# A change to a kernel

A Trainium2 kernel in raw Bass. Each change is traced through the code before it is run; then its result is given, and at the end why.

## The inputs

From the reference program:

~~~python
D_MODEL = 1024
BATCH = 1
SEQ = 256
DEPTH = 2
N_META = 16
BLK = 128
PAD = BLK - N_META
ROPE_THETA = 10000.0
EPS = 1e-6
NEG = -1e30
FOX_HEADS = 8
FOX_DH = 64
MLA_HEADS = 8
MLA_NOPE = 64
MLA_ROPE = 32
MLA_V = 64
MLA_QLORA = 384
MLA_KVLORA = 256
SWA_HEADS = 8
SWA_KV_HEADS = 2
SWA_DH = 64
WINDOW = 128
BRANCH_W = 512
N_BRANCH = 3
SPLIT_SIZES = (
    FOX_HEADS * FOX_DH, FOX_HEADS * FOX_DH, FOX_HEADS * FOX_DH, FOX_HEADS, BRANCH_W,
    MLA_QLORA, MLA_KVLORA, MLA_ROPE, BRANCH_W,
    SWA_HEADS * SWA_DH, SWA_KV_HEADS * SWA_DH, SWA_KV_HEADS * SWA_DH, BRANCH_W,
    N_BRANCH * D_MODEL,
)
N_IN = sum(SPLIT_SIZES)
MIX_W = D_MODEL // 4
N_BRANCH_2 = 4
CHUNK = 64
ROPE_BASE = 10000.0
CONV_K = 4
RET_HEADS = 4
RET_DK = MIX_W // RET_HEADS
RET_DV = MIX_W // RET_HEADS
SSD_HEADS = 4
SSD_P = MIX_W // SSD_HEADS
SSD_N = 128
SSD_GROUPS = 2
SSD_CONV_CH = MIX_W + 2 * SSD_GROUPS * SSD_N
GLA_HEADS = 4
GLA_DK = MIX_W // (2 * GLA_HEADS)
GLA_DV = MIX_W // GLA_HEADS
def setup_inputs(seed=0):
    out = dict(first_inputs(seed))
    for name, value in second_inputs(seed + 1).items():
        if name != "x":
            out[name + "_2"] = value
    return out
def setup_inputs(seed=0):
    import zlib
    import numpy as np
    out = dict(_drawn_inputs(seed))
    spreads = {}
    factors = {'norm_g': 3.106,
     'g_cq': 8.0,
     'g_ckv': 6.299,
     'sinks': 5.607,
     'ret_norm_g_2': 20.437,
     'ssd_conv_b_2': 3.099,
     'ssd_norm_g_2': 11.948,
     'gla_b_alpha_2': 3.5,
     'gla_norm_g_2': 21.0,
     'ml_conv_b_2': 7.532,
     'ml_b_i_2': 64.0,
     'ml_norm_g_2': 22.315,
     'final_norm_g_2': 7.742,
     'ffn_norm_g_2': 6.651}
    for name, (base, spread) in spreads.items():
        noise = np.random.default_rng([zlib.crc32(name.encode()), seed]).standard_normal(out[name].shape)
        drawn = base * np.exp(spread * noise) if base else spread * noise
        out[name] = jnp.asarray(drawn.astype(out[name].dtype))
    for name, factor in factors.items():
        out[name] = (out[name] * factor).astype(out[name].dtype)
    return out
~~~

## The kernel

This version passes the check below. Parts that the changes do not touch are left out, as marked.

~~~python
from contextlib import ExitStack
import numpy as np
import concourse.bass as bass
from concourse import mybir
F32 = mybir.dt.float32
F32R = mybir.dt.float32r
U32 = mybir.dt.uint32
ALU = mybir.AluOpType
ACT = mybir.ActivationFunctionType
AX = mybir.AxisListType
P = 128
D = 1024
KT = D // P
DEPTH = 2
META = 16
SEQ = 256
TA = META + SEQ
# ... lines 18 to 22 left out
NHIGH = 2
AHEAD = 4
TT = [(0, META), (META, P), (META + P, P)]
HEADS = 8
LV = [64, 32, 16, 8, 4, 2, 1]
# ... lines 28 to 33 left out
def constants():
# ... lines 35 to 37 left out
        full = np.zeros((P, a.shape[1]), f)
        full[:a.shape[0]] = a
        at = sum(x.shape[1] for x in parts)
# ... lines 41 to 73 left out
    first = sum(x.shape[1] for x in parts)
# ... lines 75 to 82 left out
    put("first", np.tile(np.arange(8, 0, -1, dtype=f), (P, 1)))
# ... lines 84 to 89 left out
def build(nc, a, consts, out, events, moe_on=True):
    ccols, _, c_shared, c_first = constants()
    with ExitStack() as ctx:
# ... lines 93 to 106 left out
        def carve(*shape):
            n = int(np.prod(shape))
            top[0] += n
            first = top[0] - n
# ... lines 111 to 117 left out
        def high_places(*shape):
            _, v = carve_both(*shape)
# ... lines 120 to 123 left out
        h, hl = carve_both(KT, TA)
        at_hh = top[0]
        hf, hh = high_places(KT, TA)
# ... lines 127 to 129 left out
        sq = carve(KT, TA)
        rstd = carve(2, TA)
        eps = carve(1)
# ... lines 133 to 136 left out
        stat = carve(2, 16)
# ... lines 138 to 147 left out
        zs = carve(12, TA)
# ... lines 149 to 151 left out
        qw, kw = carve(HEADS, TA), carve(2, TA)
# ... lines 153 to 160 left out
        T = SEQ
        c_all = sum(n for _, n in ccols.values())
        gates2 = carve(32, T)
        zs2 = carve(8, T)
# ... lines 165 to 192 left out
        x2, h2 = x[:, :, META:TA], h[:, :, 0:T]
# ... lines 194 to 219 left out
        TB = banks[4:6]
        XB = banks[6]
# ... lines 222 to 229 left out
        def sig(name, *key, by=1):
            s = family(name)
            counts[name] += by
            new[(name, *key)] = counts[name]
            value_of[0] = s, counts[name]
            return s, by
        def at(name, *key):
            return family(name), events.get((name, *key), 1)
# ... lines 238 to 241 left out
        chunks = []
        last_use = {}
        splits = []
        tiles = []
        tile_use = {}
        tile_of = {}
        phase_end = []
        def full(eng, *name):
            n = unit[name]
            eng.wait_ge(*at(f"acc_full{n % 2}", *name))
            return ACC[n % 2]
# ... lines 253 to 257 left out
        def evacuated(*name):
            n = unit[name]
            return family(f"acc_free{n % 2}"), n // 2 + 1
        class Steps:
            def __init__(self, eng, own):
                self.eng, self.own, self.last = eng, own, None
            def __call__(self, ins, signal=None):
                s, by = signal or sig(self.own)
                ins.then_inc(s, by)
                self.last = value_of[0]
            def settle(self):
                if self.last:
                    self.eng.wait_ge(*self.last)
        pcol, pcol2, param_dmas = {}, {}, []
# ... lines 272 to 281 left out
        def small(name, src, n, at_=0):
# ... lines 283 to 295 left out
        n1, par1, pcol1 = len(param_dmas), par, pcol
# ... lines 297 to 336 left out
        def scores2(pe, l, i):
# ... lines 338 to 340 left out
            elif l == 0:
                pe.wait_ge(*at("y_ready", 12 * DEPTH - 1))
            lo = 64 * (hd % 2)
# ... lines 344 to 391 left out
        def up_parts(F, m):
            c, (f0, nf) = next((c, s_) for c, s_ in enumerate(STEPS) if s_[0] <= F < s_[0] + s_[1])
            raw = mring[c % 3][:, 2048 * m:2048 * m + KT * nf * P].rearrange("p (k c) -> p k c", k=KT)
# ... lines 395 to 397 left out
        def mlp(pe, l):
# ... lines 399 to 409 left out
            for c, (f0, nf) in enumerate(STEPS):
                for f in range(nf):
                    F = f0 + f
# ... lines 413 to 415 left out
                    high, low = (v[:, 0:2 * KT * P].rearrange("p (m k c) -> p m k c", m=2, k=KT)
                                 for v in (hring_r[F % NHIGH], wring_r[F % NSLOT]))
                    for m in range(2):
                        for k in range(KT):
                            if F == 0 and m == 0:
                                pe.wait_ge(*at("h_ready", ("ffn", l), k))
# ... lines 422 to 428 left out
        def transposes(pe, g):
# ... lines 430 to 432 left out
            if g >= 2:
                pe.wait_ge(*at("pt_act", g - 2))
            c = 0
            p = sm[g % 2]
            for qt, (q0, nq) in enumerate(TT):
                for kt in range(qt + 1):
                    k0, nk = TT[kt]
                    dst = (XB[0:nk, q0:q0 + nq], TB[g % 2][0:nk, q0 - META:q0 - META + nq],
                           TB[g % 2][0:nk, 256:384])[kt]
                    ins = pe.transpose(dst, p[0:nq, c + k0:c + k0 + nk], const("ident", nq)[:, 0:nq])
                c += q0 + nq
            ins.then_inc(*sig("pt_full", g))
        def pv(pe, g):
            kind, hd = g % 24 // 8, g % 8
            pe.wait_ge(*at("pt_act", g))
            pe.wait_ge(*at("pt_dve", g))
            if g % 2 == 0 and g >= 2:
                pe.wait_ge(*at("y_ready", g // 2 - 1))
            v, v0 = ((vf, 64 * hd), (vm, 64 * hd), (vw, 64 * (hd // 4)))[kind]
            o0 = 64 * (hd % 2)
            for nk, t, rhs, q0 in ((META, 0, ptx[g % 2][0:META, :], 0), (P, 1, ptm[g % 2][:, 0:256], META),
                                   (P, 2, ptm[g % 2][:, 256:384], META + P)):
                ins = pe.matmul(OB[o0:o0 + 64, q0:TA], v[0:nk, t, v0:v0 + 64], rhs,
                                start=(t == 0), stop=(t == 2), skip_group_check=True)
            if hd % 2:
# ... lines 458 to 464 stand in the diff
            with eng.Fori(0, n) as p:
                if prologue:
                    prologue(p)
                with eng.Fori(0, EXPERTS) as e:
                    body(p * EXPERTS + e, e, p)
            return n
        def moe_pe(pe, gemm, open_group):
            for t in range(2):
                gemm(("logit", t), [(h2[:, k, t * P:(t + 1) * P], par2[:, pcol2["router"][0] + 8 * k:pcol2["router"][0] + 8 * k + 8])
# ... lines 474 to 486 left out
            pe.wait_ge(*evacuated("total"))
            pe.wait_ge(*evacuated("htok", 1, 1))
# ... lines 489 to 503 left out
            def body(it, e, p):
# ... lines 505 to 518 left out
                for c, (f0, nf) in enumerate(STEPS):
                    pe.wait_ge(family(f"m_w13_{c % 4}"), it * 96 + 32 * (c // 4 + 1))
                    for f in range(nf):
                        F = f0 + f
# ... lines 523 to 543 left out
        def moe_sync(sp):
            def body(it, e, p):
                for c, (f0, nf) in enumerate(STEPS):
                    sp.wait_ge(family("m_slot_free"), it * 12 + c + 1)
                    lo, hi = f0 * P, (f0 + nf) * P
# ... lines 549 to 556 left out
        def moe_act(act):
            A, cp = nc.scalar.activation, nc.scalar.copy
            for t in range(2):
                for c in range(2):
                    b = full(act, "htok", t, c)
                    cp(htok[:, t, 512 * c:512 * c + 512], b[:, :]).then_inc(*free("htok", t, c))
            act.wait_ge(*at("top_diff"))
            A(route[:, 7, 0:2], route[:, 6, 0:2], ACT.Exp).then_inc(*sig("top_exp"))
            def prologue(p):
                for e in range(EXPERTS):
                    act.wait_ge(family("m_gt_full"), p * EXPERTS + e + 1)
                    cp(gt[0:CAP, e, :], (XB, OB)[e % 2][0:CAP, 0:T]).then_inc(family("m_gt"), 1)
            def body(it, e, p):
                for F in range(NF):
                    act.wait_ge(family("m_up"), it * F2 + F + 1)
                    A(hid[F % 2][:, 0:CAP], ACC[F % 2][:, 0:CAP], ACT.Tanh, scale=0.5).then_inc(family("m_tanh"), 1)
                act.wait_ge(family("m_slot_free"), it * 12 + 12 + SLOTS4)
                cp(ye[0:CAP, 0:512], SB[0][0:CAP, :]).then_inc(family("m_ya"), 1)
# ... lines 575 to 667 left out
        fresh = []
        @block.tensor
        def _(pe):
            def open_group(name):
                n = unit[name] = len(unit)
                if n >= 2:
                    old = next(k for k, v in unit.items() if v == n - 2)
                    pe.wait_ge(*evacuated(*old))
                return ACC[n % 2]
            def gemm(name, mms, out, chunk=None):
                bank = open_group(name)
                key = fresh.pop() if fresh else None
                for i, (lhsT, rhs) in enumerate(mms):
                    if key is not None:
                        pe.wait_ge(*at("h_ready", key, i))
                    ins = pe.matmul(out(bank), lhsT, rhs, start=(i == 0), stop=(i == len(mms) - 1))
                ins.then_inc(*sig(f"acc_full{unit[name] % 2}", *name))
                if chunk is not None:
                    last_use[chunk] = (f"acc_full{unit[name] % 2}", *name)
            def chunk(pieces):
                n = len(chunks)
                chunks.append(pieces)
# ... lines 690 to 721 stand in the diff
                last_use[n] = event
                for i in range(first, tile + 1):
# ... lines 724 to 731 stand in the diff
                return [(0, KT, hi - lo, w[l][:, lo:hi].rearrange("(k p) c -> p k c", p=P))]
            def feat(name, ch, w, c0, m, src, n, kt=KT):
                gemm(name, [(w[:, k, c0:c0 + m], src[:, k, 0:n]) for k in range(kt)], lambda b: b[0:m, 0:n], ch)
            pe.wait_ge(*at("tables"))
            pe.wait_ge(*at("x_loaded", 2))
            xs = gates.rearrange("p a b -> p (a b)")
            for j in range(KT):
                bank = open_group(("xt", j))
                for t, (t0, nt) in enumerate(TT):
                    ins = pe.transpose(bank[:, t0:t0 + nt], xs[0:nt, t * D + j * P:t * D + (j + 1) * P],
                                       const("ident", nt)[:, 0:nt])
                ins.then_inc(*sig(f"acc_full{j % 2}", "xt", j))
            def rope2(name):
                pe.wait_ge(*evacuated(*name))
                gemm(("rot", *name), [(const("rot64"), asc[:, rope_no[name] % 2, 0:T])], lambda b: b[:, 0:T])
            def sum_squares(name, key, n):
                bank = open_group(name)
                for k in range(KT):
                    pe.wait_ge(*at("squares", key, k))
# ... lines 751 to 753 left out
            for l in range(DEPTH):
# ... lines 755 to 778 left out
                for j in range(4):
# ... lines 780 to 782 left out
                    if j == 1:
                        if l == 0:
                            pe.wait_ge(*at("tables1"))
                        pe.wait_ge(*evacuated("kr", l))
                        gemm(("krr", l), [(const("rot32", 32), asc[0:32, 3, :])], lambda b: b[0:32, 0:TA])
                        pe.wait_ge(*evacuated("cq", l, 4))
                        gemm(("sscq", l), [(const("ones"), sq[:, k, :]) for k in range(3)], lambda b: b[:, 0:TA])
                        gemm(("ssckv", l), [(const("ones"), sq[:, k, :]) for k in (3, 4)], lambda b: b[:, 0:TA])
                def rope_group(name, m, mat):
                    pe.wait_ge(*evacuated(*name))
# ... lines 793 to 828 left out
                pe.wait_ge(*evacuated("mv", l, 2))
# ... lines 830 to 832 left out
                for i in range(24):
                    g = 24 * l + i
                    kind, hd = i // 8, i % 8
                    q, kk, K = ((qf, kf, 65), (qm, km, 96), (qw, kw, 64))[kind]
# ... lines 837 to 846 left out
                        transposes(pe, g - 1)
                    if i % 2 == 0:
                        ch = split_chunk(win, l, 4520 + 128 * i, 4520 + 128 * i + 256)
                    feat3(("g", l, i), ch, i % 2 * P, P, TA)
                    if i > 0:
# ... lines 852 to 870 stand in the diff
            def tok(name, ch, c0, m):
                for t in range(2):
                    tok3((*name, t), ch, c0, m, t * P, P)
            def norm2(key):
                sum_squares(("ss2", key), key, T)
            win = a["w_in_2"]
            for l in range(DEPTH):
                norm2(("mix", l))
                ch = split_chunk(win, l, 0, 256)
                for j in range(2):
                    feat3(("rq", l, j), ch, j * P, P, T)
                ch = split_chunk(win, l, 256, 512)
                for j in range(2):
                    rope2(("rq", l, j))
                    feat3(("rk", l, j), ch, j * P, P, T)
                tok(("rv", l), split_chunk(win, l, 512, 768), 0, 256)
# ... lines 887 to 913 left out
                pe.wait_ge(*evacuated("ga", l))
# ... lines 915 to 953 left out
                for i in range(12, 16):
                    pv2(pe, l, i)
                gate_units(2)
                pe.wait_ge(*at("o_squares", l))
                for k, (mat, parts_) in enumerate(NORMS):
# ... lines 959 to 974 stand in the diff
                norm2(("ffn", l))
                if l == 0:
                    chunks_before_ffn[0] = len(chunks)
                    fresh.pop()
                    mlp(pe, l)
                elif moe_on:
                    moe_pe(pe, gemm, open_group)
            norm2(("final",))
            fresh.pop()
# ... lines 984 to 991 left out
        def _(sp):
            def ring_chunk(n):
                if n >= NSLOT:
                    sp.wait_ge(*at(*last_use[n - NSLOT]))
                for o, k, c, src in chunks[n]:
                    sp.dma_start(wring[n % NSLOT][:, o:o + k * c].rearrange("p (k c) -> p k c", k=k), src)\
                        .then_inc(*sig(f"w_loaded{n % NSLOT}", n, by=16))
            def mlp_step(c):
# ... lines 1000 to 1002 left out
                lo, hi = f0 * P, (f0 + nf) * P
                for m, w in enumerate((a["ffn_w1_2"], a["ffn_w3_2"])):
                    sp.dma_start(mring[c % 3][:, 2048 * m:2048 * m + KT * nf * P].rearrange("p (k c) -> p k c", k=KT),
                                 w[0][:, lo:hi].rearrange("(k p) c -> p k c", p=P)).then_inc(*sig(f"mlp_w13_{c % 3}", c, by=16))
                sp.dma_start(mring[c % 3][:, 4096:4096 + nf * D].rearrange("p (k c) -> p k c", k=nf),
                             a["ffn_w2_2"][0][lo:hi, :].rearrange("(k p) c -> p k c", p=P))\
                    .then_inc(*sig(f"mlp_w2_{c % 3}", c, by=16))
            xs = gates.rearrange("p a b -> p (a b)")
            sp.dma_start(xs[0:META, 0:D], a["meta_tokens"]).then_inc(*sig("x_loaded", 0, by=16))
            for t in range(2):
                sp.dma_start(xs[:, (t + 1) * D:(t + 2) * D], a["x"][0, t * P:(t + 1) * P, :])\
                    .then_inc(*sig("x_loaded", t + 1, by=16))
            sp.dma_start(cs, consts[:, 0:c_shared]).then_inc(*sig("tables", by=16))
# ... lines 1016 to 1028 left out
            for t in range(2):
                for c in range(2):
                    sp.wait_ge(*evacuated("yt", t, c))
                    sp.dma_start(out[0, t * P:(t + 1) * P, 512 * c:512 * c + 512], ytok[:, t, 512 * c:512 * c + 512])\
                        .then_inc(*sig("out_stored", by=16))
            sp.wait_ge(*at("out_stored"))
        @block.gpsimd
        def _(pool):
            pl = Steps(pool, "pool_own")
            pl(pool.memset(eps[:, :], EPS))
            pl.settle()
            pl(pool.memset(stat[:, :, :], 0.0))
            pl.settle()
            pl(pool.memset(qf[64:65, :, :], 1.0), sig("memory_set"))
            split_no = [0]
            def low_parts(until):
                while split_no[0] < until:
# ... lines 1046 to 1054 stand in the diff
            for l in range(DEPTH):
                low_parts(before_gates[l])
                pool.wait_ge(*at("c_ready", l))
                for hd in range(HEADS):
                    pool.dma_start(kf[64:65, hd, :], tsc[hd:hd + 1, 3, :]).then_inc(*sig("c_moved", l, by=16))
                pool.wait_ge(*at("kr_ready", l))
# ... lines 1061 to 1067 stand in the diff
            pl.settle()
# ... lines 1069 to 1075 stand in the diff
            for F in range(NF):
                pool.wait_ge(*at("up_high", F))
                for m in range(2):
                    _, raw, high, _, low = up_parts(F, m)
                    pl.settle()
                    pl(pool.tensor_tensor(low, raw, high, ALU.subtract), sig("up_split", F) if m else None)
            low_parts(phase_end[2] + AHEAD)
            pool.wait_ge(*at("ffn_done"))
            pl.settle()
            for v in (agla, xbc[:, :, 0:3], mqk[:, :, 0:3], rows):
                pl(pool.memset(v, 0.0), sig("memory_set2", 1) if v is rows else None)
                pl.settle()
            low_parts(phase_end[3])
        @block.scalar
        def _(act):
            A, cp = nc.scalar.activation, nc.scalar.copy
            st = Steps(act, "act_own")
            for i, (dst, src) in enumerate(param_dmas[:n1]):
                act.dma_start(dst, src, allow_slow_non_contiguous=True).then_inc(*sig("params", i, by=16))
            act.dma_start(cs1, consts[:, c_shared:c_first]).then_inc(*sig("tables1", by=16))
            high_no = [0]
            def freed_by(i):
# ... lines 1098 to 1142 stand in the diff
                    for j in range(4):
                        b = full(act, nm, l, j)
                        st(cp(dst[0:64, 2 * j, :], b[0:64, 0:TA]))
                        st(cp(dst[0:64, 2 * j + 1, :], b[64:128, 0:TA]), free(nm, l, j))
                        ahead(nm, l, j)
                for c in range(2):
                    for t, (t0, nt) in enumerate(TT):
                        b = full(act, "fv", l, t, c)
                        st(cp(vf[0:nt, t, 256 * c:256 * c + 256], b[0:nt, 0:256]), free("fv", l, t, c))
                    ahead("fv", l, 2, c)
                act.wait_ge(*evacuated("ff", l))
                st(A(asc[0:8, 0, :], tsc[0:8, 0, :], ACT.Abs))
                st.settle()
                st(A(asc[0:8, 1, :], asc[0:8, 0, :], ACT.Exp, scale=-1.0))
                st.settle()
                st(A(asc[0:8, 2, :], asc[0:8, 1, :], ACT.Ln, bias=1.0), sig("logf_ln", l))
# ... lines 1159 to 1210 left out
                for i in range(24):
# ... lines 1212 to 1214 left out
                    s_ = stat[:, g % 2, :]
                    act.wait_ge(*at("neg_max", g))
                    if kind == 2:
                        st(A(s_[:, 12:15], s_[:, 3:6], ACT.Exp, bias=pc(f"sinks{l}", hd)))
                    c = 0
                    for t, (t0, nt) in enumerate(TT):
                        n = t0 + nt
                        st(A(sm[g % 2][0:nt, c:c + n], sm[g % 2][0:nt, c:c + n], ACT.Exp, scale=sc,
                             bias=s_[0:nt, 3 + t:4 + t], accum_out=s_[0:nt, 6 + t:7 + t]),
                           sig("p_exp", g) if t == 2 else None)
                        c += n
                    if i:
                        pt_copy(g - 1)
# ... lines 1228 to 1244 stand in the diff
                b = full(act, *name)
                act.wait_ge(*at("rope_done", r - 2))
                st.settle()
                st(cp(asc[:, r % 2, 0:T], b[:, 0:T]), free(*name))
                ahead(*name)
            def gate2(l, j):
                b = full(act, "gz", l, j)
                st(A(zs2[:, j, :], b[:, 0:T], ACT.Tanh, scale=0.5), free("gz", l, j) if j >= 6 else sig("gz_tanh", l, j))
                ahead("gz", l, j)
            def copy_unit(dst, name, part, scale=1.0):
                b = full(act, *name)
# ... lines 1256 to 1262 stand in the diff
                act.wait_ge(*at("par2_ready"))
                for nm in ("rq", "rk"):
                    for j in range(2):
                        rope_raw2((nm, l, j))
                for t in range(2):
# ... lines 1268 to 1293 left out
                act.wait_ge(*evacuated("mf", l))
                act.wait_ge(*evacuated("al", l))
# ... lines 1296 to 1319 left out
                for n in range(9):
                    if n < 8:
                        act.wait_ge(*at("level_arg", l, n + 1))
                        st(A(lx[(n + 1) % 2], lx[(n + 1) % 2], ACT.Exp), sig("level_exp", l, n + 1))
                    gate_tanh(GATES_LEVEL[n])
                act.wait_ge(*at("o2_done", l))
                st(A(squ, o2, ACT.Square), sig("o_squares", l))
                gate_tanh(2)
                for k in range(7):
                    name = ("ssm", l, k)
                    b = full(act, *name)
                    st(A(roots[:, k, :], b[:, 0:T], ACT.Sqrt, bias=eps[:, 0:1], scale=1.0 / (256 if k == 2 else 64)),
                       free(*name))
                gate_tanh(3)
                def up_high(F):
                    if F >= NHIGH:
                        act.wait_ge(*at("up1", F - NHIGH))
                    for m in range(2):
# ... lines 1338 to 1348 stand in the diff
                        act.wait_ge(*at("up0", F))
                        if F >= 2:
                            act.wait_ge(*at("hidden", F - 2))
                        else:
                            act.wait_ge(*at("h_ready", ("ffn", l), KT - 1))
                        st(A(hid[F % 2], UB[F % 2][0][:, 0:T], ACT.Tanh, scale=0.5), sig("up_tanh", F))
                        if F + NHIGH < NF:
                            up_high(F + NHIGH)
# ... lines 1357 to 1359 left out
            norm2(("final",), lambda k: at("moe_added"))
            for t in range(2):
                for c in range(2):
                    b = full(act, "yt", t, c)
                    cp(ytok[:, t, 512 * c:512 * c + 512], b[:, :]).then_inc(*free("yt", t, c))
        @block.vector
        def _(dve):
# ... lines 1367 to 1371 left out
                st(V.tensor_copy(x[:, j, :], b[:, 0:TA]), free("xt", j))
            dve.wait_ge(*at("params", n1 - 1))
            dve.wait_ge(*at("tables1"))
            for l in range(DEPTH):
                c = pcol1[f"negsink{l}"][0]
                st(V.tensor_scalar(par1[:, c:c + 8], par1[:, c - 8:c], -1.0, None, ALU.mult))
            def normalise(name, slot, gcol, src, dst, tiles, done, n=TA, d0=0, then=None):
                dve.wait_ge(*evacuated(*name))
                st.settle()
                st(V.reciprocal(rstd[:, slot, 0:n], rstd[:, slot, 0:n]))
                st.settle()
                for i, k in enumerate(tiles):
                    st(V.scalar_tensor_tensor(out=dst[:, k, 0:n - d0], in0=src[:, k, d0:n], scalar=pc(gcol, i),
                                              in1=rstd[:, slot, d0:n], op0=ALU.mult, op1=ALU.mult),
                       done(i) if done else None)
                    if then and i:
# ... lines 1388 to 1393 stand in the diff
            def silu_tile(l, j):
                b = full(dve, "z", l, j)
                dve.wait_ge(*at("z_tanh", l, j))
                st(V.scalar_tensor_tensor(out=zs[:, j, :], in0=zs[:, j, :], scalar=1.0, in1=b[:, 0:TA],
                                          op0=ALU.add, op1=ALU.mult), free("z", l, j))
            for l in range(DEPTH):
                normalise(("ss", l), 0, f"norm_g{l}", x, h, range(KT), lambda k: sig("h_raw", l, k),
                          then=lambda k: low_h(l, k, TA))
# ... lines 1402 to 1450 left out
                def gated(pair):
                    dve.wait_ge(*at("o_full", pair))
# ... lines 1453 to 1455 left out
                for i in range(24):
# ... lines 1457 to 1459 left out
                    s_ = stat[:, g % 2, :]
# ... lines 1461 to 1484 left out
                    if kind == 2:
                        st(V.tensor_tensor(s_[:, 6:9], s_[:, 6:9], s_[:, 12:15], ALU.add))
                        st.settle()
                    st(V.reciprocal(s_[:, 9:12], s_[:, 6:9]))
                    st.settle()
                    c = 0
                    for t, (t0, nt) in enumerate(TT):
                        n = t0 + nt
                        st(V.tensor_scalar(sm[g % 2][0:nt, c:c + n], sm[g % 2][0:nt, c:c + n],
                                           s_[0:nt, 9 + t:10 + t], None, ALU.mult),
                           sig("p_ready", g) if t == 2 else None)
# ... lines 1496 to 1503 stand in the diff
                        if n == 0 and j == 0:
                            dve.wait_ge(*evacuated("g", l, 23))
                        st.settle()
                        dst = sq[:, j, :] if n == 0 else tsc[:, j % 4, :]
                        st(V.scalar_tensor_tensor(out=dst, in0=gates[:, n * 8 + j, :], scalar=1.0, in1=b[:, 0:TA],
                                                  op0=ALU.add, op1=ALU.mult), free("br", l, n, j))
# ... lines 1510 to 1516 stand in the diff
                                              op0=ALU.mult, op1=ALU.add), free("wo", l, j))
            normalise(("ss", DEPTH), 0, "final_g", x, x2, range(KT), lambda k: sig("x2_ready", k), d0=META)
            S3, TS, TTn = V.scalar_tensor_tensor, V.tensor_scalar, V.tensor_tensor
            dve.wait_ge(*at("params2"))
            st.settle()
            for l in range(DEPTH):
                for nm, n in (("ret_g", 2), ("gla_g", 2), ("ml_g", 2), ("d", 2)):
                    c = pcol2[f"{nm}{l}"][0]
                    st(TS(par2[:, c:c + n], par2[:, c:c + n], 0.5, None, ALU.mult),
                       sig("par2_ready") if (l, nm) == (DEPTH - 1, "d") else None)
            def norm2(key, g, out_sig, then=None):
                name = ("ss2", key)
                dve.wait_ge(*evacuated(*name))
                st.settle()
                st(V.reciprocal(rstd[:, 0, 0:T], rstd[:, 0, 0:T]))
                st.settle()
                for k in range(KT):
                    st(S3(out=h2[:, k, :], in0=x2[:, k, :], scalar=pc(g, k), in1=rstd[:, 0, 0:T], op0=ALU.mult,
                          op1=ALU.mult), out_sig(k))
                    if then and k:
                        then(k - 1)
                if then:
                    then(KT - 1)
# ... lines 1540 to 1551 left out
            def conv_sum(l, j):
                src, nm, jj = (xbc[:, j, :], "ssd", j) if j < 6 else (mqk[:, j - 6, :], "ml", j - 6)
                dve.wait_ge(*(evacuated("xbc", l, j) if j < 6 else evacuated("mqk", l, jj)))
# ... lines 1555 to 1566 left out
            def pair_done(l, pair):
                m, p = ORDER2[pair // 2], pair % 2
                dve.wait_ge(*at("o2_full", 8 * l + pair))
                dst = o2[:, 2 * m + p, :]
# ... lines 1571 to 1589 left out
            for l in range(DEPTH):
# ... lines 1591 to 1670 left out
                def level(n):
# ... lines 1672 to 1678 left out
                    s_ = (*LV, P)[n - 1]
# ... lines 1680 to 1710 left out
                st(V.tensor_copy(stat[0:1, 0, 14:15], stat[0:1, 0, 13:14]), sig("o2_done", l))
                for k in range(7):
                    dve.wait_ge(*evacuated("ssm", l, k))
                st(V.reciprocal(roots[:, :, :], roots[:, :, :]))
                st.settle()
                for m, (nm, k0) in enumerate((("ret", 0), ("ssd", 2), ("gla", 3), ("ml", 5))):
                    for p in range(2):
                        j = 2 * m + p
                        k = 2 if m == 1 else k0 + p
                        dst = zs2[:, j, :] if m == 1 else tsc[:, j % 4, 0:T]
                        st.settle()
                        st(S3(out=dst, in0=o2[:, j, :], scalar=pc(f"{nm}_g{l}", p), in1=roots[:, k, :], op0=ALU.mult,
                              op1=ALU.mult), sig("y2_ready", l, m) if m == 1 and p else None)
                        if m != 1:
# ... lines 1725 to 1730 stand in the diff
                        b = full(dve, "br2", l, n, j)
                        if n == 0 and j == 0:
                            dve.wait_ge(*evacuated("g2", l, 31))
                        st.settle()
                        dst = sq[:, j, 0:T] if n == 0 else tsc[:, j % 4, 0:T]
                        st(S3(out=dst, in0=gates2[:, n * 8 + j, :], scalar=1.0, in1=b[:, 0:T], op0=ALU.add,
                              op1=ALU.mult), free("br2", l, n, j))
# ... lines 1738 to 1744 stand in the diff
                    st(S3(out=x2[:, j, :], in0=b[:, 0:T], scalar=0.5, in1=x2[:, j, :], op0=ALU.mult, op1=ALU.add),
                       free("wo2", l, j))
                if l == 0:
                    norm2(("ffn", l), f"ffn_g{l}", lambda k: sig("h_raw", ("ffn", l), k),
                          lambda k: low_h(("ffn", l), k, T))
                else:
                    norm2(("ffn", l), f"ffn_g{l}", lambda k: sig("h_ready", ("ffn", l), k))
# ... lines 1752 to 1775 left out
    for _ in range(2):
# ... lines 1777 to 1783 left out
~~~

## The check

Each version is built for the chip and then run in the instruction-level simulator with its race detector on. The run must end, and the outputs must be finite and agree with the reference within bounds. A version can fail by a data race, a semaphore race, a deadlock, NaN or inf, wrong values, a read of memory that it has not written, or a refusal by the build. The simulator fills memory that was never written with NaN and refuses most reads of bytes that still belong to an earlier tile.

## Change 1, to the kernel above

~~~diff
--- before.py
+++ after.py
@@ -458,7 +458,11 @@
                 ins.then_inc(*sig("o_full", g // 2))
         F2 = NF
         BANKS2, SLOTS4 = 2, 4
-        before_gates = {}
+        before_gates, after_gates = {}, {}
+        def branch_slots(n):
+            return range(4 * (n % 2), 4 * (n % 2) + 4)
+        def merged_slot(j):
+            return (j + 4) % KT
         def turns(eng, prologue, body):
             eng.wait_ge(*at("passes_known"))
             n = eng.value_load(passes[0:1, :], min_val=1, max_val=PASSES)
@@ -690,32 +694,34 @@
                 pe.wait_ge(*at(f"w_loaded{n % NSLOT}", n))
                 return n, [wring[n % NSLOT][:, o:o + k * c].rearrange("p (k c) -> p k c", k=k) for o, k, c, _ in pieces]
             def split_chunk(w, l, lo, hi):
-                n, c = len(chunks), hi - lo
-                chunks.append(w_cols(w, l, lo, hi))
-                first = len(tiles)
-                cuts = (0, P, c) if c > P + 16 else (0, c)
-                splits.append((n, c, first))
+                c = hi - lo
+                return split_pieces(w[l][:, lo:hi], KT, c, (0, P, c) if c > P + 16 else (0, c))
+            def split_pieces(src, kt, c, cuts):
+                n, first = len(chunks), len(tiles)
+                chunks.append([(0, kt, c, src.rearrange("(k p) c -> p k c", p=P))])
+                splits.append((n, kt, c, first))
                 tiles.extend((len(splits) - 1, c0, c1) for c0, c1 in zip(cuts, cuts[1:]))
                 high, low = hring_r[(len(splits) - 1) % NHIGH], wring_r[n % NSLOT]
-                return n, first, *(v[:, 0:KT * c].rearrange("p (k c) -> p k c", k=KT) for v in (high, low))
+                return n, first, *(v[:, 0:kt * c].rearrange("p (k c) -> p k c", k=kt) for v in (high, low))
             seen = [-1]
-            def gemm3(name, ch, c0, m, operands, out):
+            def gemm3(name, ch, c0, m, operands, out, slots=tuple(range(KT)), key=None):
                 n, first, high, low = ch
                 tile = max(i for i in range(first, len(tiles)) if tiles[i][1] < c0 + m)
                 if tile > seen[0]:
                     pe.wait_ge(*at("w_split", tile))
                     seen[0] = tile
                 bank = open_group(name)
-                key = fresh.pop() if fresh else None
+                key = fresh.pop() if fresh else key
                 kinds = ((high, hh, "h_high"), (high, hl, "h_ready"), (low, hh, None))
-                order = [(k, i) for k in range(KT) for i in range(3)]
+                kt = range(len(slots))
+                order = [(k, i) for k in kt for i in range(3)]
                 if key is not None:
-                    order = [(k, i) for k in range(KT) for i in (0, 2)] + [(k, 1) for k in range(KT)]
+                    order = [(k, i) for k in kt for i in (0, 2)] + [(k, 1) for k in kt]
                 for k, i in order:
                     w_, h_, event = kinds[i]
                     if key is not None and event:
                         pe.wait_ge(*at(event, key, k))
-                    lhsT, rhs = operands(w_[:, k, c0:c0 + m], h_[:, k, :])
+                    lhsT, rhs = operands(w_[:, k, c0:c0 + m], h_[:, slots[k], :])
                     ins = pe.matmul(out(bank), lhsT, rhs, start=((k, i) == order[0]), stop=((k, i) == order[-1]))
                 event = f"acc_full{unit[name] % 2}", *name
                 ins.then_inc(*sig(*event))
@@ -724,8 +730,8 @@
                     if tiles[i][2] > c0:
                         tile_use[i] = event
                 tile_of[name] = tile
-            def feat3(name, ch, c0, m, n):
-                gemm3(name, ch, c0, m, lambda w_, h_: (w_, h_[:, 0:n]), lambda b: b[0:m, 0:n])
+            def feat3(name, ch, c0, m, n, **kw):
+                gemm3(name, ch, c0, m, lambda w_, h_: (w_, h_[:, 0:n]), lambda b: b[0:m, 0:n], **kw)
             def tok3(name, ch, c0, m, t0, nt):
                 gemm3(name, ch, c0, m, lambda w_, h_: (h_[:, t0:t0 + nt], w_), lambda b: b[0:nt, 0:m])
             def w_cols(w, l, lo, hi):
@@ -852,19 +858,18 @@
                         pv(pe, g - 1)
                 transposes(pe, 24 * l + 23)
                 pv(pe, 24 * l + 23)
+                after_gates[l] = len(tiles)
                 for n in range(3):
-                    pe.wait_ge(*at("y_ready", 12 * l + 4 * n + 3))
                     for j in range(KT):
                         if j % 4 == 0:
-                            ch, (w,) = chunk([(0, 4, 512, a["w_branch"][l, n][:, j * P:(j + 4) * P]
-                                               .rearrange("(k p) c -> p k c", p=P))])
-                        gemm(("br", l, n, j), [(w[:, k, j % 4 * P:(j % 4 + 1) * P], zs[:, 4 * n + k, :]) for k in range(4)],
-                             lambda b: b[:, 0:TA], ch)
-                pe.wait_ge(*at("merged_ready", l))
+                            ch = split_pieces(a["w_branch"][l, n][:, j * P:(j + 4) * P], 4, 512, (0, 256, 512))
+                        feat3(("br", l, n, j), ch, j % 4 * P, P, TA, slots=branch_slots(n),
+                              key=None if j else ("branch", l, n))
                 for j in range(KT):
                     if j % 2 == 0:
-                        ch, (w,) = chunk(w_cols(a["w_out"], l, j * P, (j + 2) * P))
-                    feat(("wo", l, j), ch, w, j % 2 * P, P, sq, TA)
+                        ch = split_chunk(a["w_out"], l, j * P, (j + 2) * P)
+                    feat3(("wo", l, j), ch, j % 2 * P, P, TA, slots=[merged_slot(k) for k in range(KT)],
+                          key=None if j else ("merged", l))
                 phase_end.append(len(tiles))
             sum_squares(("ss", DEPTH), DEPTH, TA)
             fresh.pop()
@@ -959,16 +964,14 @@
                     gemm(("ssm", l, k), [(const(mat), squ[:, t, :]) for t in parts_], lambda b: b[:, 0:T])
                 gate_units(3)
                 for n in range(4):
-                    ch, (w,) = chunk([(0, 2, D, a["w_branch_2"][l, n].rearrange("(k p) c -> p k c", p=P))])
-                    pe.wait_ge(*at("y2_ready", l, n))
+                    ch = split_pieces(a["w_branch_2"][l, n], 2, D, (0, 512, D))
                     for j in range(KT):
-                        gemm(("br2", l, n, j), [(w[:, k, j * P:(j + 1) * P], zs2[:, 2 * n + k, :]) for k in range(2)],
-                             lambda b: b[:, 0:T], ch)
-                pe.wait_ge(*at("merged_ready", DEPTH + l))
+                        feat3(("br2", l, n, j), ch, j * P, P, T, slots=(2 * n, 2 * n + 1),
+                              key=None if j else ("branch2", l, n))
                 for j in range(KT):
                     if j % 2 == 0:
-                        ch, (w,) = chunk(w_cols(a["w_out_2"], l, j * P, (j + 2) * P))
-                    feat(("wo2", l, j), ch, w, j % 2 * P, P, sq, T)
+                        ch = split_chunk(a["w_out_2"], l, j * P, (j + 2) * P)
+                    feat3(("wo2", l, j), ch, j % 2 * P, P, T, key=None if j else ("merged2", l))
                 phase_end.append(len(tiles))
                 if l and moe_on:
                     pe.sem_inc(family("m_slot_free"), 3)
@@ -1046,9 +1049,9 @@
                     i = split_no[0]
                     split_no[0] += 1
                     s_, c0, c1 = tiles[i]
-                    n, c, _ = splits[s_]
+                    n, kt, c, _ = splits[s_]
                     pool.wait_ge(*at("w_high", i))
-                    raw, high, low = (v[:, 0:KT * c].rearrange("p (k c) -> p k c", k=KT)[:, :, c0:c1]
+                    raw, high, low = (v[:, 0:kt * c].rearrange("p (k c) -> p k c", k=kt)[:, :, c0:c1]
                                       for v in (wring[n % NSLOT], hring[s_ % NHIGH], wring_r[n % NSLOT]))
                     pl.settle()
                     pl(pool.tensor_tensor(low, raw, high, ALU.subtract), sig("w_split", i))
@@ -1061,7 +1064,9 @@
                 pl.settle()
                 pl(pool.tensor_copy(km[64:96, 1:8, :], km[64:96, 0:1, :].broadcast_to((32, 7, TA))),
                    sig("kr_spread", l))
-                low_parts(phase_end[l])
+                if l == 0:
+                    low_parts(phase_end[l])
+            low_parts(after_gates[DEPTH - 1] + AHEAD)
             pool.wait_ge(*at("pt_act", 24 * DEPTH - 1))
             pool.wait_ge(*at("o_full", 12 * DEPTH - 1))
             pool.dma_start(cs2, consts[:, c_first:c_all]).then_inc(*sig("tables2", by=16))
@@ -1069,7 +1074,9 @@
             for v in (agla, xbc[:, :, 0:3], mqk[:, :, 0:3]):
                 pl(pool.memset(v, 0.0))
                 pl.settle()
-            pool.wait_ge(*at("merged_ready", DEPTH - 1))
+            low_parts(phase_end[DEPTH - 1])
+            pool.wait_ge(*at("merged", DEPTH - 1, KT - 1))
+            pl.settle()
             pl(pool.memset(rows, 0.0), sig("memory_set2", 0))
             low_parts(phase_end[2])
             pool.wait_ge(*at(*last_use[chunks_before_ffn[0] - 1]))
@@ -1098,45 +1105,51 @@
                 s_, _, _ = tiles[i]
                 if s_ < NHIGH:
                     return -1
-                (_, c, first), (_, c_old, old), (_, _, after) = splits[s_], splits[s_ - NHIGH], splits[s_ - NHIGH + 1]
-                return min(old + i - first, after - 1) if c_old == c else after - 1
+                (_, *form, first), (_, *form_old, old), after = splits[s_], splits[s_ - NHIGH], splits[s_ - NHIGH + 1][3]
+                return min(old + i - first, after - 1) if form_old == form else after - 1
             def high_parts(until, done=None):
                 while high_no[0] < until and (done is None or freed_by(high_no[0]) <= done):
                     i = high_no[0]
                     high_no[0] += 1
                     s_, c0, c1 = tiles[i]
-                    n, c, first = splits[s_]
+                    n, kt, c, first = splits[s_]
                     if i == first:
                         act.wait_ge(*at(f"w_loaded{n % NSLOT}", n))
                     if freed_by(i) >= 0:
                         act.wait_ge(*at(*tile_use[freed_by(i)]))
-                    raw, high = (v[:, 0:KT * c].rearrange("p (k c) -> p k c", k=KT)[:, :, c0:c1]
+                    raw, high = (v[:, 0:kt * c].rearrange("p (k c) -> p k c", k=kt)[:, :, c0:c1]
                                  for v in (wring[n % NSLOT], hring_r[s_ % NHIGH]))
                     cp(high, raw).then_inc(*sig("w_high", i))
             def ahead(*name):
                 if name in tile_of:
                     tile = tile_of[name]
-                    high_parts(min(tile + 1 + AHEAD, min(e for e in (*phase_end, *before_gates.values()) if e > tile)), tile)
+                    high_parts(min(tile + 1 + AHEAD, min(e for e in (*phase_end[2:], *before_gates.values()) if e > tile)), tile)
+            def follow(*name):
+                full(act, *name)
+                ahead(*name)
+            def high_tile(key, k, src, slot, n):
+                st.settle()
+                cp(hh[:, slot, 0:n], src).then_inc(*sig("h_high", key, k))
             def high_h(key, n):
                 for k in range(KT):
                     act.wait_ge(*at("h_raw", key, k))
                     cp(hh[:, k, 0:n], h[:, k, 0:n]).then_inc(*sig("h_high", key, k))
             high_parts(AHEAD)
             act.wait_ge(*at("memory_set"))
-            def squares(key, src, n, ready, last=None):
-                act.wait_ge(*(last or ready(0)))
-                st(A(stat[0:1, 1, 14:15], eps[0:1, :], ACT.Sqrt))
+            def squares(key, src, n, ready, group=None):
                 for k in range(KT):
-                    act.wait_ge(*(ready(k)))
+                    if group:
+                        follow(*group(k))
+                    act.wait_ge(*ready(k))
                     if k == 0:
-                        act.wait_ge(*(last or ready(KT - 1)))
+                        st(A(stat[0:1, 1, 14:15], eps[0:1, :], ACT.Sqrt))
                     st(A(sq[:, k, 0:n], src[:, k, 0:n], ACT.Square), sig("squares", key, k))
             def root(name, slot, dim, n=TA):
                 b = full(act, *name)
                 st(A(rstd[:, slot, 0:n], b[:, 0:n], ACT.Sqrt, bias=eps[:, 0:1], scale=1.0 / dim), free(*name))
             for l in range(DEPTH):
-                squares(l, x, TA, lambda k: evacuated("wo", l - 1, k) if l else evacuated("xt", k))
-                high_parts(phase_end[l - 1] + AHEAD if l else 0)
+                squares(l, x, TA, lambda k: evacuated("wo", l - 1, k) if l else evacuated("xt", k),
+                        (lambda k: ("wo", l - 1, k)) if l else None)
                 root(("ss", l), 0, D)
                 high_h(l, TA)
                 for nm, dst in (("fq", qf), ("fk", kf)):
@@ -1228,17 +1241,40 @@
                     b = full(act, "g", l, i)
                     st(A(gates[:, i, :], b[:, 0:TA], ACT.Tanh, scale=0.5), free("g", l, i))
                     ahead("g", l, i)
+                def high_branch(n):
+                    act.wait_ge(*at("y_ready", 12 * l + 4 * n + 3))
+                    for k, slot in enumerate(branch_slots(n)):
+                        high_tile(("branch", l, n), k, zs[:, 4 * n + k, :], slot, TA)
+                def high_merged(j):
+                    act.wait_ge(*at("merged", l, j))
+                    high_tile(("merged", l), j, sq[:, j, :], merged_slot(j), TA)
+                high_branch(0)
                 pt_copy(24 * l + 23)
-            act.wait_ge(*at("o_full", 12 * DEPTH - 1))
-            act.wait_ge(*at("y_ready", 12 * DEPTH - 1))
-            act.wait_ge(*at("pt_act", 24 * DEPTH - 1))
-            for i, (dst, src) in enumerate(param_dmas[n1:]):
-                act.dma_start(dst, src, allow_slow_non_contiguous=True).then_inc(*sig("params2", by=16))
-            squares(DEPTH, x, TA, lambda k: evacuated("wo", DEPTH - 1, k))
+                high_branch(1)
+                later = []
+                if l == DEPTH - 1:
+                    act.wait_ge(*at("o_full", 12 * DEPTH - 1))
+                    act.wait_ge(*at("y_ready", 12 * DEPTH - 1))
+                    later = param_dmas[n1:]
+                for n in range(3):
+                    for j in range(KT):
+                        follow("br", l, n, j)
+                        for dst, src in later[(n * KT + j) * 4:(n * KT + j + 1) * 4]:
+                            act.dma_start(dst, src, allow_slow_non_contiguous=True).then_inc(*sig("params2", by=16))
+                        if n == 1 and j == 0:
+                            high_branch(2)
+                        if n == 2 and 1 <= j < 5:
+                            high_merged(j - 1)
+                assert len(later) <= 4 * 3 * KT
+                for j in range(4, KT):
+                    high_merged(j)
+            squares(DEPTH, x, TA, lambda k: evacuated("wo", DEPTH - 1, k), lambda k: ("wo", DEPTH - 1, k))
             root(("ss", DEPTH), 0, D)
             act.wait_ge(*at("memory_set2", 0))
-            def norm2(key, ready, last=None):
-                squares(key, x2, T, ready, last)
+            def norm2(key, ready, group=None, then=None):
+                squares(key, x2, T, ready, group)
+                if then:
+                    then()
                 root(("ss2", key), 0, D, T)
             def rope_raw2(name):
                 r = rope_no[name]
@@ -1256,7 +1292,8 @@
                 st(A(dst, b[part, 0:dst.shape[-1]], ACT.Copy, scale=scale), free(*name))
                 ahead(*name)
             for l in range(DEPTH):
-                high_parts(phase_end[DEPTH + l - 1] + AHEAD)
+                if l:
+                    high_parts(phase_end[DEPTH] + AHEAD)
                 norm2(("mix", l), lambda k: at("x2_ready", k) if l == 0 else at("mlp_added", 0, k))
                 high_h(("mix", l), T)
                 act.wait_ge(*at("memory_set2", l))
@@ -1338,11 +1375,25 @@
                         c, raw, _, high, _ = up_parts(F, m)
                         act.wait_ge(*at(f"mlp_w13_{c % 3}", c))
                         st(cp(high, raw), sig("up_high", F) if m else None)
-                if l == 0:
+                for n in range(4):
+                    act.wait_ge(*at("y2_ready", l, n))
+                    for k in range(2):
+                        high_tile(("branch2", l, n), k, zs2[:, 2 * n + k, :], 2 * n + k, T)
+                def high_merged2(j):
+                    act.wait_ge(*at("merged2", l, j))
+                    high_tile(("merged2", l), j, sq[:, j, 0:T], j, T)
+                for n in range(4):
+                    for j in range(KT):
+                        follow("br2", l, n, j)
+                        if n == 3 and 1 <= j < 7:
+                            high_merged2(j - 1)
+                high_merged2(6)
+                high_merged2(7)
+                def first_up():
                     act.wait_ge(*at(*last_use[splits[tiles[phase_end[2] - 1][0]][0]]))
                     for F in range(NHIGH):
                         up_high(F)
-                norm2(("ffn", l), lambda k: evacuated("wo2", l, k))
+                norm2(("ffn", l), lambda k: evacuated("wo2", l, k), lambda k: ("wo2", l, k), None if l else first_up)
                 if l == 0:
                     high_h(("ffn", l), T)
                     for F in range(NF):
@@ -1388,6 +1439,9 @@
                         then(i - 1)
                 if then:
                     then(KT - 1)
+            def low_tile(key, k, src, slot, n):
+                dve.wait_ge(*at("h_high", key, k))
+                st(V.tensor_tensor(hl[:, slot, 0:n], src, hf[:, slot, 0:n], ALU.subtract), sig("h_ready", key, k))
             def low_h(key, k, n):
                 dve.wait_ge(*at("h_high", key, k))
                 st(V.tensor_tensor(hl[:, k, 0:n], h[:, k, 0:n], hf[:, k, 0:n], ALU.subtract), sig("h_ready", key, k))
@@ -1496,8 +1550,15 @@
                         c += n
                     if i >= 2 and i % 2 == 0:
                         gated(g // 2 - 1)
+                def low_branch(n):
+                    for k, slot in enumerate(branch_slots(n)):
+                        low_tile(("branch", l, n), k, zs[:, 4 * n + k, :], slot, TA)
+                def low_merged(j):
+                    low_tile(("merged", l), j, sq[:, j, :], merged_slot(j), TA)
                 pt_copy(24 * l + 23)
+                low_branch(0)
                 gated(12 * l + 11)
+                low_branch(1)
                 for n in range(3):
                     for j in range(KT):
                         b = full(dve, "br", l, n, j)
@@ -1510,7 +1571,13 @@
                         if n:
                             st.settle()
                             st(V.tensor_tensor(sq[:, j, :], sq[:, j, :], dst, ALU.add),
-                               sig("merged_ready", l) if n == 2 and j == 7 else None)
+                               sig("merged", l, j) if n == 2 else None)
+                        if n == 1 and j == 0:
+                            low_branch(2)
+                        if n == 2 and 1 <= j < 5:
+                            low_merged(j - 1)
+                for j in range(4, KT):
+                    low_merged(j)
                 for j in range(8):
                     b = full(dve, "wo", l, j)
                     st(V.scalar_tensor_tensor(out=x[:, j, :], in0=b[:, 0:TA], scalar=0.5, in1=x[:, j, :],
@@ -1725,6 +1792,10 @@
                             st.settle()
                             st(S3(out=zs2[:, j, :], in0=zs2[:, j, :], scalar=1.0 if m == 3 else 0.0, in1=dst,
                                   op0=ALU.add, op1=ALU.mult), sig("y2_ready", l, m) if p else None)
+                for j in range(KT):
+                    low_tile(("branch2", l, j // 2), j % 2, zs2[:, j, :], j, T)
+                def low_merged2(j):
+                    low_tile(("merged2", l), j, sq[:, j, 0:T], j, T)
                 st.settle()
                 for n in range(4):
                     for j in range(KT):
@@ -1738,7 +1809,11 @@
                         if n:
                             st.settle()
                             st(TTn(sq[:, j, 0:T], sq[:, j, 0:T], dst, ALU.add),
-                               sig("merged_ready", DEPTH + l) if n == 3 and j == 7 else None)
+                               sig("merged2", l, j) if n == 3 else None)
+                        if n == 3 and 1 <= j < 7:
+                            low_merged2(j - 1)
+                low_merged2(6)
+                low_merged2(7)
                 st(V.tensor_copy(stat[0:1, 0, 14:15], stat[0:1, 0, 13:14]), sig("mix_done", l))
                 for j in range(KT):
                     b = full(dve, "wo2", l, j)
~~~

### Trace

1. The diff in order:
- `after_gates`, `branch_slots` (0-3 or 4-7) and `merged_slot` ((j+4)%8) are added.
- `split_chunk` becomes `split_pieces`. `splits` rows become (n, kt, c, first), and `gemm3` takes `slots` and `key`.
- `br`, `wo`, `br2` and `wo2` change from plain gemms over zs/sq/zs2 to `feat3` over hh/hl. The PE waits `y_ready`, `merged_ready` and `y2_ready` go.
- Pool: `low_parts` bounds change, and the `rows` memset waits on `merged` 7.
- ACT: `freed_by` compares forms, `ahead` drops phase_end[0:2], and `follow`, `high_tile`, `high_branch`, `high_merged` and `high_merged2` appear. `squares` loses `last`, and the params2 DMAs are spread over the `br` loop.
- DVE: `low_tile`, `low_branch` and `low_merged` appear, and `merged`/`merged2` are signalled per tile.

2. Sizes. kt*c is 4*512 = 2048, 2*1024 = 2048 and 8*256 = 2048, so these three forms fill the same ring extent. Unpacking `(_, *form, first)` from a 4-tuple gives form [kt, c], and `[3]` is first. `splits[...][0]` in `first_up` is still n. Nothing is wrong here.

3. Do branch tiles overwrite hh/hl while gates read them? ACT passes `full(act, "g", l, 23)` before `high_branch(0)`, so the last gate gemm has completed. DVE writes hl only after `dve.wait_ge(*at("h_high", key, k))`. Branch 2 reuses slots 0-3 after `follow("br", l, 1, 0)`, and br(0,7) finished before that because matmuls complete in program order. Merged 0-3 use slots 4-7, whose reader, branch 1, is done by br(2,1). Merged 4-7 use slots 0-3 after br(2,7). All are ordered.

4. Does DVE read its own fresh sq without a settle in `low_tile`? A DRAIN does not make that safe, per the Trainium skill's VectorE page. The read waits for h_high, however, which ACT raises only after `act.wait_ge(*at("merged", l, j))`, the completion of the add. That chain closes it.

5. `squares` now overwrites sq[:,0] after wo(0) alone. wo(0) itself waits for h_ready of all eight merged tiles, so ACT and DVE have finished reading sq. The dropped wait for the last tile was needed only while `wo` read sq directly.

6. Removed PE waits: `y_ready`/`merged_ready` are replaced by `key`. With a key, `order` waits h_high per k and then h_ready per k, on j = 0, before any later j. The dropped `pt_act` wait before params2 is implied by `o_full` 23, since pv waits pt_act.

7. Does `high_parts` block ACT at a bad point? It issues tile i when `freed_by(i) <= done`, then executes `act.wait_ge(*at(*tile_use[freed_by(i)]))`. `tile_use` is the LAST gemm using the tile, while `done` is the tile of the gemm just followed, which may be its first user. So `follow` on the first user can block until the last user completes. Each place where DVE needs ACT meanwhile has to be run.

8. Block 1, n = 2. Splits: j0-3 have tiles T, T+1; j4-7 have T+2, T+3; wo starts at T+4. At follow(2,2), done = T+1. Tile T+4 has form (8,256) against (4,512), so freed_by = T+1, and ACT waits for br(2,3). PE needs br(2,1) evacuated for that, and DVE does so before its `low_merged(1)` stalls. It proceeds. At follow(2,6), ACT waits for br(2,7), but DVE's in-loop `low_merged` ends at j = 4 with merged 3, already supplied. It proceeds too. At n = 1, j = 0, ACT waits only for br(1,1), which needs br(0,7) evacuated; that holds.

9. Block 2, n = 3, layer 0. The chunk (2,1024) has cuts (0,512,1024). Tile T0 serves j = 0..3 and T0+1 serves j = 4..7. The wo2 splits follow: T0+2, T0+3, then T0+4, T0+5, up to phase_end = T0+10.
- T0+2 and T0+3: the form differs, `after` = T0, freed_by = T0-1, so they were already issued.
- T0+4: the form differs, `after` = T0+2, freed_by = T0+1. At follow(3,0) through follow(3,3), done = T0, so it is held back.
- follow(3,4): done = T0+1, until = min(T0+1+1+4, T0+10) = T0+6. Tile T0+4 is issued, and ACT waits on tile_use[T0+1] = acc_full of br2(3,7).

10. State of ACT there: `if n == 3 and 1 <= j < 7: high_merged2(j - 1)` has run for j = 1, 2, 3, that is merged 0, 1, 2. `high_merged2(3)` stands after the blocked follow(3,4).

11. DVE: after br2(3,4) it signals free(3,4), adds, signals merged2 4, then runs `low_merged2(3)`. That waits for h_high of ("merged2", 0), 3, which ACT has not raised. DVE does not reach `full(dve, "br2", l, 3, 5)`.

12. PE: ACC has two banks and `open_group` waits `evacuated` of unit n-2. br2(3,5) needs (3,3) freed, and br2(3,6) needs (3,4) freed; both are. br2(3,7) needs (3,5) freed, which only DVE signals. So ACT waits for PE's (3,7), PE for DVE's (3,5), and DVE for ACT's h_high 3. Can something else raise that h_high? Its only source is ACT's in-order queue. The cycle is closed and depends on no timing.

13. Could T0+4 have been issued earlier, so that follow(3,4) does nothing? The `done` test forbids it up to j = 3, and no call with `done=None` lies between. In the printed `gemm3`, `if tiles[i][2] > c0: tile_use[i] = event` overwrites up to j = 7 (1024 > 896). The cycle stands.

14. Remaining places. Pool's `low_parts(after_gates[1] + AHEAD)` needs four tiles past the gates. The last g `ahead` issues them with freed_by at most A-1, where A = after_gates[1]. `first_up` waits only for wo2's last use and loads. The MoE slot placement against hh/hring is left out of the print and comes later in the run.

15. Weighing: block 1 runs through and nothing printed there races. The first layer of block 2 is forecast to stop at br2 n = 3, with ACT, DVE and PE in a certain cycle on every schedule, before any output is written.

Verdict before the run: it deadlocks (chance of passing: 4 in 100).

### Result

The version deadlocked.

~~~text
DeadlockException: Deadlock detected!
simulate(): machine quiescent with 20 timeline(s) still parked — deadlock:
  Core 0: PE waits for ACT, ACT waits for PE.
  The program has branches, so an instruction said to be still to come may never run.
  Core 0: PE is stuck at I-8033 (Matmult, kernel.py:725): acc_free0 (Sem108) is 193 and must be >= 194. ACT I-16810 (Activation, kernel.py:1149) would add 1, but 
~~~

## Trying a fix

Steps 9 to 12 found it. PE's Matmult at line 725 fits `gemm3` for br2(3,7), short of (3,5)'s release. Line 1149 is `root`, likely only a later `acc_free0` increment. The message is cut. ACT must supply merged2 3 before waiting for br2(3,7).

~~~diff
--- before.py
+++ after.py
@@ -1385,7 +1385,8 @@
                 for n in range(4):
                     for j in range(KT):
-                        follow("br2", l, n, j)
+                        full(act, "br2", l, n, j)
                         if n == 3 and 1 <= j < 7:
                             high_merged2(j - 1)
+                        ahead("br2", l, n, j)
                 high_merged2(6)
                 high_merged2(7)
~~~

At j = 4 ACT now raises h_high for merged2 3 before `ahead` waits for br2(3,7). DVE can finish `low_merged2(3)` and free (3,5), so PE can issue (3,7). Slots 6 and 7 are still written after the loop. Block 1 needs no such change, by step 8. The patch adds no increment and no space. The remaining risk is a hidden fault in the left-out MoE slots or overlaid buffers, which this stop would have masked. Chance of passing: 66 in 100.

The patched version passed the check.

The run confirms that the build and simulation pass, in both layers of block 2; the patched version was not run on a chip. It cures the fault: at n = 3, j = 4 the copy for merged2 3 now precedes the wait for br2(3,7). It gives up only issuing that loop's weight copies ahead of the merged copies. `follow` can still block on a tile's last user elsewhere; block 1 relies on the positions in step 8.

## Why change 1 failed

The deciding rule comes from the code: an in-order engine that waits for a tile's last user must first have supplied all that the other engines need to reach that user. The guard in `high_parts` tests a tile number, which the first user already satisfies.

Before the change br2 was a plain `gemm` over `zs2`. It had no entry in `tile_of`, and after its wait for the last gate at n = 0, j = 0, DVE needed nothing from ACT inside that loop. ACT and DVE queues are strict FIFO in the Trainium skill's PSUM page, so a chip would hang too; not run.

The trace in hindsight. The forecast was right. Step 7 decided it by setting the test on `done` against the wait on `tile_use`; steps 9 to 12 followed it to the cycle, and they hold on a recount. The message, as far as it is printed, names PE and ACT but neither DVE nor the gemm, so by itself it makes the place only likely. The patched version changes only the order inside the br2 loop and passes, which bears the place out. Step 14 left the MoE placement to unprinted lines; the pass shows no second fault there.

To carry over. When an in-order engine prefetches into a ring slot shared by several gemms, check that its guard tests the slot's last user. If it tests an earlier one, run each blocked point against what the other engines still need from that engine.
